# A change to a kernel

A Trainium2 kernel in Tile. Each change is traced through the code before it is run; then its result is given, and at the end why.

## The reference

~~~python
import jax, jax.numpy as jnp
from jax import lax
import numpy as np
D_MODEL = 2048
BATCH = 1
SEQ = 256
DEPTH = 1
DEC_BATCH = 8
DEC_SEQ = 4
PAST_LEN = 2048
PAGE_SIZE = 128
CONV_DIM = D_MODEL // 2
CONV_GROUPS = 8
CONV_WIDTH = 3
SG_DIM = D_MODEL // 2
SG_GROUPS = 8
SG_HEAD = SG_DIM // SG_GROUPS
CHUNK = 128
D_FF = -(-8 * D_MODEL // (3 * 256)) * 256
N_MOD = 6
EPS = 1e-6
IN_SPLITS = (CONV_DIM, CONV_DIM, CONV_DIM, SG_DIM, SG_DIM, D_MODEL, D_MODEL)
IN_COLS = sum(IN_SPLITS)
kernel_name = "hybrid_shortconv_gmlp_decoder_step"
def _rms(x, gain):
    xf = x.astype(jnp.float32)
    y = xf * lax.rsqrt(jnp.mean(xf * xf, axis=-1, keepdims=True) + EPS)
    return (y * gain.astype(jnp.float32)).astype(x.dtype)
def _layer(x, c, conv_prefix, chunk, g_mix, g_ffn, w_ada, b_ada, w_in, w_conv, g_v, w_sg, b_sg,
           w_pa, w_pb, w_out, w_ffn_in, w_ffn_out):
    n, s, _ = x.shape
    mod = (jax.nn.silu(c) @ w_ada + b_ada).reshape(n, N_MOD, 1, D_MODEL)
    sh_m, sc_m, gt_m, sh_f, sc_f, gt_f = [mod[:, i] for i in range(N_MOD)]
    h = _rms(x, g_mix) * (1 + sc_m) + sh_m
    proj = h @ w_in
    idx = np.cumsum(IN_SPLITS)[:-1].tolist()
    b_gate, c_gate, hc, u, v, ga, gb = jnp.split(proj, idx, axis=-1)
    z = c_gate * hc
    zfull = jnp.concatenate([conv_prefix.astype(z.dtype), z], axis=1)
    conv = sum(w_conv[k] * zfull[:, k:k + s] for k in range(CONV_WIDTH))
    ya = b_gate * conv
    u = jax.nn.gelu(u)
    v = _rms(jax.nn.gelu(v), g_v)
    vg = v.reshape(n, s // chunk, chunk, SG_GROUPS, SG_HEAD)
    w_causal = jnp.tril(w_sg[:, :chunk, :chunk])
    sp = jnp.einsum('gts,bnsgc->bntgc', w_causal, vg) + b_sg[:, :chunk].T[None, None, :, :, None]
    yb = u * sp.reshape(n, s, SG_DIM)
    merged = jax.nn.sigmoid(ga) * (ya @ w_pa) + jax.nn.sigmoid(gb) * (yb @ w_pb)
    x = x + gt_m * (merged @ w_out)
    h2 = _rms(x, g_ffn) * (1 + sc_f) + sh_f
    gate, up = jnp.split(h2 @ w_ffn_in, 2, axis=-1)
    x = x + gt_f * ((jax.nn.silu(gate) * up) @ w_ffn_out)
    conv_state = zfull[:, -(CONV_WIDTH - 1):]
    v_rows = vg[:, -1]
    return x, conv_state, v_rows
def setup_inputs(seed: int = 0) -> dict:
    key = jax.random.key(seed)
    ks = jax.random.split(key, 24)
    nrm = lambda k, shape, scale: jax.random.normal(k, shape, jnp.float32) * scale
    L = DEPTH
    return {
        "x_prompt": nrm(ks[0], (BATCH, SEQ, D_MODEL), 1.0),
        "x_sample": nrm(ks[1], (DEC_BATCH, DEC_SEQ, D_MODEL), 1.0),
        "state_conv": nrm(ks[2], (L, DEC_BATCH, CONV_WIDTH - 1, CONV_DIM), 1.0),
        "c_prompt": nrm(ks[3], (BATCH, D_MODEL), 1.0),
        "c_sample": nrm(ks[4], (DEC_BATCH, D_MODEL), 1.0),
        "g_mix": 1.0 + nrm(ks[5], (L, D_MODEL), 0.02),
        "g_ffn": 1.0 + nrm(ks[6], (L, D_MODEL), 0.02),
        "w_ada": nrm(ks[7], (L, D_MODEL, N_MOD * D_MODEL), 0.5 * D_MODEL ** -0.5),
        "b_ada": nrm(ks[8], (L, N_MOD * D_MODEL), 0.02),
        "w_in": nrm(ks[9], (L, D_MODEL, IN_COLS), D_MODEL ** -0.5),
        "w_conv": nrm(ks[10], (L, CONV_WIDTH, CONV_DIM), CONV_WIDTH ** -0.5),
        "g_v": 1.0 + nrm(ks[11], (L, SG_DIM), 0.02),
        "w_sg": nrm(ks[12], (L, SG_GROUPS, CHUNK, CHUNK), CHUNK ** -0.5),
        "b_sg": 1.0 + nrm(ks[13], (L, SG_GROUPS, CHUNK), 0.02),
        "w_pa": nrm(ks[14], (L, CONV_DIM, D_MODEL), CONV_DIM ** -0.5),
        "w_pb": nrm(ks[15], (L, SG_DIM, D_MODEL), SG_DIM ** -0.5),
        "w_out": nrm(ks[16], (L, D_MODEL, D_MODEL), D_MODEL ** -0.5),
        "w_ffn_in": nrm(ks[17], (L, D_MODEL, 2 * D_FF), D_MODEL ** -0.5),
        "w_ffn_out": nrm(ks[18], (L, D_FF, D_MODEL), D_FF ** -0.5),
        "g_final": 1.0 + nrm(ks[19], (D_MODEL,), 0.02),
    }
def reference(x_prompt, x_sample, state_conv, c_prompt, c_sample, g_mix, g_ffn, w_ada, b_ada,
              w_in, w_conv, g_v, w_sg, b_sg, w_pa, w_pb, w_out, w_ffn_in, w_ffn_out, g_final):
    xp, xs = x_prompt, x_sample
    conv_p, conv_s, sgv_p, sgv_s = [], [], [], []
    for l in range(DEPTH):
        params = (g_mix[l], g_ffn[l], w_ada[l], b_ada[l], w_in[l], w_conv[l], g_v[l], w_sg[l],
                  b_sg[l], w_pa[l], w_pb[l], w_out[l], w_ffn_in[l], w_ffn_out[l])
        zero_prefix = jnp.zeros((xp.shape[0], CONV_WIDTH - 1, CONV_DIM), xp.dtype)
        xp, cp, vp = _layer(xp, c_prompt, zero_prefix, CHUNK, *params)
        xs, cs, vs = _layer(xs, c_sample, state_conv[l], xs.shape[1], *params)
        conv_p.append(cp); conv_s.append(cs); sgv_p.append(vp); sgv_s.append(vs)
    y_prompt = _rms(xp, g_final)
    y_sample = _rms(xs, g_final)
    return (y_prompt, y_sample, jnp.stack(conv_p), jnp.stack(conv_s), jnp.stack(sgv_p), jnp.stack(sgv_s))
_drawn_inputs = setup_inputs
def setup_inputs(seed=0):
    import zlib
    import numpy as np
    out = dict(_drawn_inputs(seed))
    spreads = {}
    factors = {'g_ffn': 8.0, 'g_v': 7.889, 'b_sg': 24.519, 'g_final': 8.369}
    for name, (base, spread) in spreads.items():
        noise = np.random.default_rng([zlib.crc32(name.encode()), seed]).standard_normal(out[name].shape)
        drawn = base * np.exp(spread * noise) if base else spread * noise
        out[name] = __import__('jax').numpy.asarray(drawn.astype(out[name].dtype))
    for name, factor in factors.items():
        out[name] = (out[name] * factor).astype(out[name].dtype)
    return out
~~~

## The kernel

This version passes the check below. Lines that stand in the diff are not repeated here, as marked.

~~~python
import numpy as np
import concourse.bass as bass
from concourse import mybir
F32 = mybir.dt.float32
F32R = mybir.dt.float32r
ALU = mybir.AluOpType
AF = mybir.ActivationFunctionType
P = 128
D = 2048
T = 288
TP = 256
NB = 8
NS = 4
# ... lines 14 to 29 stand in the diff
    ("a5", (80, 84, 88, 92), 4, 1),
# ... lines 31 to 41 stand in the diff
    "f2": (22, 11, 1),
    "f3": (33, 11, 1),
}
def decoder_kernel(tc, d):
    nc = tc.nc
    from contextlib import ExitStack
    with ExitStack() as es:
        def pool(name, bufs=1, **kw):
            return es.enter_context(tc.tile_pool(name=name, bufs=bufs, **kw))
        pc = pool("const")
        pw = pool("wstream")
        pslot = pool("slots", SLOTS)
        ptmp = pool("tmp", 5)
        pps = pool("psum", 4, space=bass.MemoryType.PSUM)
        _body(tc, nc, d, pc, pw, pslot, ptmp, pps)
def _body(tc, nc, d, pc, pw, pslot, ptmp, pps):
    ids = [0]
    def nm(s):
        ids[0] += 1
        return f"{s}_{ids[0]}"
    def const(name, shape, dt=F32):
        return pc.tile(shape, dt, tag=name, name=name)
    def slot(dt=F32, shape=(P, T)):
        return pslot.tile(list(shape), dt, tag="s", name=nm("s"), padded_shape=[P, T])
    def tmp(dt=F32):
        return ptmp.tile([P, T], dt, tag="t", name=nm("t"))
    def psmain():
        return pps.tile([P, 512], F32, tag="main", name=nm("pm"), bufs=4)
    def psmisc():
        return pps.tile([P, 512], F32, tag="misc", name=nm("px"), bufs=3)
    V, A, G, PE, SY = nc.vector, nc.scalar, nc.gpsimd, nc.tensor, nc.sync
    ct = const("ct", [P, 16, NC])
    SY.dma_start(ct, d["c"])
    cp = const("cp", [P, C_END])
    SY.dma_start(cp, d["cpack"])
    bada = cp[:, C_BADA : C_BADA + 96]
    gmix = cp[:, C_GMIX : C_GMIX + 16]
    gffn = cp[:, C_GFFN : C_GFFN + 16]
    gfin = cp[:, C_GFIN : C_GFIN + 16]
    wconv = cp[:, C_WCONV : C_WCONV + 24].rearrange("p (m k) -> p m k", k=3)
    state = cp[:, C_STATE : C_STATE + 128].rearrange("p (m b k) -> p m b k", m=8, k=2)
# ... lines 83 to 88 stand in the diff
    ones = const("ones", [P, P])
    V.memset(ones, 1.0)
    mhalf = const("mhalf", [P, 3])
    V.memset(mhalf, -0.5)
    cs = const("cs", [P, 16, 32])
    V.memset(cs, 0.0)
    ctt = const("ctt", [P, 16, NC])
    A.activation(ctt, ct, AF.Tanh, scale=0.5)
    V.scalar_tensor_tensor(ctt, ctt, 1.0, ct, ALU.add, ALU.mult)
    V.tensor_scalar(cs[:, :, :NC], ctt, 0.5, None, ALU.mult)
    mod = const("mod", [P, 96, NC])
# ... lines 100 to 128 stand in the diff
        return ap.unsqueeze(2).to_broadcast([P, NB, NS])
    def split(a):
        hi = slot(F32R)
        A.copy(hi, a)
        lo = slot(F32R)
        V.tensor_tensor(lo, a, hi.bitcast(F32), ALU.subtract)
        return hi, lo
    def modulate(kt, rb, gm, sh0):
# ... lines 137 to 158 stand in the diff
        V.tensor_scalar(q, q, GC, 1.0, ALU.mult, ALU.add)
# ... lines 160 to 168 stand in the diff
        cur = {}
        def __init__(self, unit, blk):
# ... lines 171 to 196 stand in the diff
            if (self.blk + 1) * self.nk == 16:
# ... lines 198 to 211 stand in the diff
    class Blk(Step):
        def __init__(self, name, idx, rhs, sink):
            self.name, self.idx, self.rhs, self.sink = name, idx, rhs, sink
# ... lines 215 to 233 stand in the diff
        def run(self):
            for j in range(self.nm):
                ps = psmain()
                for k in range(self.nk):
                    wh, wl = self.parts[j * self.nk + k]
                    ah, al = self.rhs(self.k0 + k)
                    first, last = k == 0, k == self.nk - 1
                    PE.matmul(ps[:, :T], wh, ah, start=first, stop=False)
# ... lines 242 to 247 stand in the diff
        def load(self):
            pass
        split = load
        def run(self):
            self.f()
    units = {u[0]: u for u in ADA_UNITS}
    def ada(name):
        u = units[name]
# ... lines 256 to 272 stand in the diff
            V.scalar_tensor_tensor(
                gm1[:, k0:k1, :],
                mod[:, 16 + k0 : 16 + k1, :],
                1.0,
                gmix[:, k0:k1].unsqueeze(2).to_broadcast([P, k1 - k0, NC]),
                ALU.add,
                ALU.mult,
            )
            for k in range(k0, k1):
                h1[k] = modulate(k, S["rb1"], gm1, 0)
        return Do(f)
    part = {}
    def sinkA(m, ps):
        part[m] = slot()
        A.copy(part[m], ps[:, :T])
    def sinkB(m, ps):
        V.tensor_tensor(part[m], ps[:, :T], part[m], ALU.add)
    ya, yb, u2 = {}, {}, {}
    vn, wsg = {}, {}
    def sinkC(m, ps):
        a = part[m]
        V.tensor_tensor(a, ps[:, :T], a, ALU.add)
# ... lines 295 to 302 stand in the diff
        elif m >= 40:
            A.activation(a, a, AF.Tanh, scale=0.5)
        elif m >= 16:
            mix_conv(m - 16)
    def mix_conv(j):
        b, c, hc = part.pop(j), part.pop(8 + j), part.pop(16 + j)
        z = tmp()
        V.tensor_tensor(z, c, hc, ALU.mult)
        V.tensor_copy(zout[:, j, 0:2], z[:, TP - 2 : TP])
        V.tensor_copy(zout[:, j, 2:].rearrange("p (b k) -> p b k", k=2), sam(z[:, TP:])[:, :, 2:])
        zs = ptmp.tile([P, NB, 6], F32, tag="zs", name=nm("zs"), bufs=2)
        V.tensor_copy(zs[:, :, 0:2], state[:, j])
        V.tensor_copy(zs[:, :, 2:], sam(z[:, TP:]))
        o = tmp()
        w = [wconv[:, j, k : k + 1] for k in range(3)]
        V.tensor_scalar(o[:, :TP], z[:, :TP], w[2], None, ALU.mult)
        V.scalar_tensor_tensor(o[:, 1:TP], z[:, : TP - 1], w[1], o[:, 1:TP], ALU.mult, ALU.add)
        V.scalar_tensor_tensor(o[:, 2:TP], z[:, : TP - 2], w[0], o[:, 2:TP], ALU.mult, ALU.add)
        os = sam(o[:, TP:])
        V.tensor_scalar(os, zs[:, :, 2:], w[2], None, ALU.mult)
        V.scalar_tensor_tensor(os, zs[:, :, 1:5], w[1], os, ALU.mult, ALU.add)
        V.scalar_tensor_tensor(os, zs[:, :, 0:4], w[0], os, ALU.mult, ALU.add)
        V.tensor_tensor(o, o, b, ALU.mult)
        ya[j] = split(o)
# ... lines 327 to 333 stand in the diff
            SY.dma_start(t, d["gv"][:, 256 * i : 256 * i + 256])
            S["gv"].append(t)
    def v_transpose():
        rv = S["rv"]
        for i in range(4):
            for tb in range(3):
                w = 128 if tb < 2 else 32
                ps = psmisc()
                for q in range(2):
                    a = part[32 + 2 * i + q]
                    PE.transpose(ps[:w, 128 * q : 128 * q + 128], a[:, 128 * tb : 128 * tb + w], ident)
                t = slot(shape=(P, 256))
                V.scalar_tensor_tensor(
                    t[:w], ps[:w, :256], rv[:w, tb : tb + 1], S["gv"][i][:w], ALU.mult, ALU.mult
                )
                vn[tb, i] = t
                if tb == 1:
                    G.dma_start(d["o_vp"][:, 256 * i : 256 * i + 256], t)
                if tb == 2:
# ... lines 353 to 358 stand in the diff
            tv = t.rearrange("p (g t) -> p g t", g=2)
            G.tensor_tensor(tv, tv, mask.unsqueeze(1).to_broadcast([P, 2, P]), ALU.mult)
            b = slot(shape=(P, 256))
            SY.dma_start(b, d["bsg"][:, 256 * i : 256 * i + 256])
            wsg[i] = (tv, b.rearrange("p (g t) -> p g t", g=2))
        t = slot(shape=(32, 256))
        SY.dma_start(t, d["wsgs"])
# ... lines 366 to 373 stand in the diff
            ps = psmisc()
            PE.matmul(ps[:, 0:128], vn[0, i][:, sl], w[:, q, :], start=True, stop=True)
            PE.matmul(ps[:, 128:256], vn[1, i][:, sl], w[:, q, :], start=True, stop=True)
            PE.matmul(ps[:, 256:288], vn[2, i][:32, sl], wsg["s"][:, g, :], start=True, stop=True)
            t = tmp()
            V.tensor_tensor(
                t[:, :TP].rearrange("p (n t) -> p n t", n=2),
                ps[:, :TP].rearrange("p (n t) -> p n t", n=2),
                b[:, q, :].unsqueeze(1).to_broadcast([P, 2, P]),
                ALU.add,
            )
            V.tensor_tensor(
                sam(t[:, TP:]), sam(ps[:, TP:T]), b[:, q, :NS].unsqueeze(1).to_broadcast([P, NB, NS]), ALU.add
            )
# ... lines 388 to 395 stand in the diff
        V.scalar_tensor_tensor(a, a, 1.0, ps[:, :T], ALU.add, ALU.mult)
        m1[m] = a
    def sink_pb(m, ps):
        b = part.pop(56 + m)
        V.scalar_tensor_tensor(b, b, 1.0, ps[:, :T], ALU.add, ALU.mult)
        a = m1.pop(m)
        V.tensor_tensor(a, a, b, ALU.add)
        mg[m] = split(a)
    def half_gt():
        V.tensor_scalar(mod[:, 32:48, :], mod[:, 32:48, :], 0.5, None, ALU.mult)
# ... lines 406 to 421 stand in the diff
        if not up:
            S["gate"] = ps
            return
        pg = S.pop("gate")
        t = tmp()
        A.activation(t, pg[:, :T], AF.Tanh, scale=0.5)
        V.scalar_tensor_tensor(t, t, 1.0, pg[:, :T], ALU.add, ALU.mult)
        V.scalar_tensor_tensor(t, t, 0.5, ps[:, :T], ALU.mult, ALU.mult)
        act[f] = split(t)
    def sink_fo(q):
        def f(m, ps):
# ... lines 433 to 494 stand in the diff
            continue
# ... lines 496 to 504 stand in the diff
    return np.ascontiguousarray(b.transpose(2, 1, 3, 0, 4)).reshape(c // (nmt * P), P, nmt * nk * P)
def _feat(v):
    return np.ascontiguousarray(v.reshape(-1, P).T)
def kernel(**inputs):
    import concourse.bacc as _bacc
    import concourse.tile as _tile
    from concourse.bass_utils import run_bass_kernel_spmd as _run
    a = {k: np.asarray(v) for k, v in inputs.items()}
    arr = {}
    xall = np.concatenate([a["x_prompt"][0], a["x_sample"].reshape(NB * NS, D)], 0)
    arr["x"] = np.ascontiguousarray(xall.reshape(T, 16, P).transpose(2, 1, 0))
    call = np.concatenate([a["c_prompt"], a["c_sample"]], 0)
    arr["c"] = np.ascontiguousarray(call.reshape(NC, 16, P).transpose(2, 1, 0))
    wsg = a["w_sg"][0]
    tt = np.arange(P)
    mask = (tt[:, None] <= tt[None, :]).astype(np.float32)
# ... lines 521 to 526 stand in the diff
                _feat(a["b_ada"][0]),
                _feat(a["g_mix"][0]),
                _feat(a["g_ffn"][0]),
                _feat(a["g_final"]),
                a["w_conv"][0].reshape(3, 8, P).transpose(2, 1, 0).reshape(P, 24),
                a["state_conv"][0].reshape(NB, 2, 8, P).transpose(3, 2, 0, 1).reshape(P, 128),
# ... lines 533 to 538 stand in the diff
    )
    arr["gv"] = np.ascontiguousarray(np.broadcast_to(a["g_v"][0][None], (P, 1024)))
    arr["bsg"] = np.ascontiguousarray(np.broadcast_to(a["b_sg"][0].reshape(1, 1024), (P, 1024)))
    arr["wsg"] = np.ascontiguousarray(wsg.transpose(2, 0, 1)).reshape(P, 1024)
    ws4 = wsg[:, :NS, :NS].transpose(2, 0, 1)
    arr["wsgs"] = np.ascontiguousarray(np.tile(ws4, (NB, 1, NB))).reshape(32, 256)
# ... lines 545 to 553 stand in the diff
        "wC": a["w_in"][0],
        "pa": a["w_pa"][0],
        "pb": a["w_pb"][0],
        "wo": a["w_out"][0],
    }
    wfi = a["w_ffn_in"][0].reshape(D, 2, DFF // P, P)
# ... lines 560 to 567 stand in the diff
    for k, v in arr.items():
        d[k] = nc.dram_tensor(f"in_{k}", v.shape, mybir.dt.from_np(v.dtype), kind="ExternalInput").ap()
    for k, s in outs.items():
        d[k] = nc.dram_tensor(k, s, F32, kind="ExternalOutput").ap()
    with _tile.TileContext(nc) as tc:
        decoder_kernel(tc, d)
    res = _run(nc, [{f"in_{k}": v for k, v in arr.items()}], core_ids=[0]).results[0]
    y = res["o_y"].reshape(P, 16, T).transpose(2, 1, 0).reshape(T, D)
    z = res["o_z"].reshape(P, 8, 18).transpose(2, 1, 0).reshape(18, 1024)
    return (
        np.ascontiguousarray(y[:TP]).reshape(1, TP, D),
        np.ascontiguousarray(y[TP:]).reshape(NB, NS, D),
        np.ascontiguousarray(z[:2]).reshape(1, 1, 2, 1024),
        np.ascontiguousarray(z[2:]).reshape(1, NB, 2, 1024),
        np.ascontiguousarray(res["o_vp"]).reshape(1, 1, P, 8, P),
        np.ascontiguousarray(res["o_vs"]).reshape(1, NB, NS, 8, P),
    )
~~~

## The check

Each version is built for the chip and then run in the instruction-level simulator with its race detector on. The run must end, and the outputs must be finite and agree with the reference within bounds. A version can fail by a data race, a semaphore race, a deadlock, NaN or inf, wrong values, a read of memory that it has not written, or a refusal by the build. The simulator fills memory that was never written with NaN and refuses most reads of bytes that still belong to an earlier tile. Tile gives a tile its slot at its first write; tiles of one tag take their slots in the order in which the code first writes them, while other ready work may be reordered; a deadlock over slots is found when the kernel is built. The race detector takes semaphore waits and drains, with what follows from them, as order. Queue order serves between TensorE's matmuls and transposes, except in the row-tile case below; on another engine it does not order a compute instruction's write after an earlier compute instruction's read, whatever the distance. It also counts as data races, when nothing orders them, two engines on one PSUM bank and 32-partition quadrant, reads included; two matmuls from different row tiles of one tiling mode into one bank and quadrant; and two Pool instructions in which different Q7 cores both read or both write the same 16 partitions, the cores being counted from each operand's start partition. A wait on an engine's compute instruction covers its earlier compute instructions. Most reads of SBUF or PSUM bytes last written under another tensor's name are refused, padding included.

## Change 1, to the kernel above

~~~diff
--- before.py
+++ after.py
@@ -14,16 +14,21 @@
 NC = 9
 DFF = 5632
 SLOTS = 100
+RAW = 4
+SEG = 4
+SPB = 4
+FILL = 3
 GK = 0.7978845608028654
 GC = 0.044715
 EPS = 1e-6
-C_BADA, C_GMIX, C_GFFN, C_GFIN, C_WCONV, C_STATE, C_ID, C_MASK, C_MASKS, C_END = np.cumsum(
-    [0, 96, 16, 16, 16, 24, 128, 128, 128, 32]
+C_BADA, C_GMIX, C_GFFN, C_GFIN, C_WCONV, C_STATE, C_ID, C_MASK, C_MASKS, C_SEL, C_SELK, C_END = np.cumsum(
+    [0, 96, 16, 16, 16, 24, 128, 128, 128, 32, 36, 18]
 ).tolist()
 ADA_UNITS = [
-    ("aA", (16, 17, 0, 1), 1, 4),
-    ("aB", (18, 21, 2, 5), 3, 1),
-    ("aC", (24, 28, 8, 12), 4, 1),
+    ("aA", (16, 16, 0, 0), 2, 4),
+    ("aB", (18, 20, 2, 4), 2, 2),
+    ("aC", (22, 26, 6, 10), 4, 1),
+    ("aD", (30, 30, 14, 14), 2, 4),
     ("a2", (32, 36, 40, 44), 4, 1),
     ("a3", (48, 52, 56, 60), 4, 1),
     ("a4", (64, 68, 72, 76), 4, 1),
@@ -31,11 +36,12 @@
 ]
 STREAMS = {
     "wA": (0, 2, 8),
-    "wB": (2, 6, 2),
-    "wC": (8, 8, 2),
+    "wB": (2, 4, 4),
+    "wC": (6, 10, 1),
     "pa": (0, 8, 2),
     "pb": (0, 8, 2),
     "wo": (0, 16, 1),
+    "fk": (0, 4, 4),
     "fi": (0, 16, 1),
     "f0": (0, 11, 1),
     "f1": (11, 11, 1),
@@ -83,6 +89,8 @@
     ident = cp[:, C_ID : C_ID + 128]
     mask = cp[:, C_MASK : C_MASK + 128]
     masks = cp[:, C_MASKS : C_MASKS + 32]
+    sel = cp[:, C_SEL : C_SEL + 36]
+    selk = cp[:, C_SELK : C_SELK + 18]
     x = const("x", [P, 16, T])
     for i in range(4):
         SY.dma_start(x[:, 4 * i : 4 * i + 4, :], d["x"][:, 4 * i : 4 * i + 4, :])
@@ -100,29 +108,51 @@
     gm1 = const("gm1", [P, 16, NC])
     gm2 = const("gm2", [P, 16, NC])
     zout = const("zout", [P, 8, 18])
-    def token_rstd(acc, n, eps, half):
+    class SquareSum:
+        def __init__(self):
+            self.acc, self.last = None, None
+        def add(self, a):
+            q = tmp() if self.last is not None else ptmp.tile([P, T], F32, tag="acc", name=nm("acc"), bufs=1)
+            A.activation(q, a, AF.Square)
+            if self.last is not None:
+                if self.acc is None:
+                    self.acc = self.last
+                else:
+                    V.tensor_tensor(self.acc, self.acc, self.last, ALU.add)
+            self.last = q
+    def token_rstd(ss, n, half=False):
+        r = ptmp.tile([P, 3], F32, tag="r", name=nm("r"), bufs=2)
+        V.memset(r, 1.0)
         ps = psmisc()
         for tb in range(3):
             w = 128 if tb < 2 else 32
-            PE.matmul(ps[:w, tb : tb + 1], acc[:, 128 * tb : 128 * tb + w], ones[:, 0:1], start=True, stop=True)
-        r = ptmp.tile([P, 3], F32, tag="r", name=nm("r"), bufs=2)
-        for sl in ((slice(0, 128), slice(0, 2)), (slice(0, 32), slice(2, 3))):
-            V.tensor_scalar(r[sl], ps[sl], 1.0 / n, eps, ALU.mult, ALU.add)
-            G.tensor_tensor(r[sl], r[sl], mhalf[sl], ALU.pow)
-            if half:
-                V.tensor_scalar(r[sl], r[sl], 0.5, None, ALU.mult)
+            for part_, first in ((ss.acc, True), (ss.last, False)):
+                PE.matmul(
+                    ps[:w, tb : tb + 1],
+                    part_[:, 128 * tb : 128 * tb + w],
+                    ones[:, 0:1],
+                    start=first,
+                    stop=not first,
+                )
+        V.tensor_scalar(r[:, 0:2], ps[:, 0:2], 1.0 / n, EPS, ALU.mult, ALU.add)
+        V.tensor_scalar(r[:32, 2:3], ps[:32, 2:3], 1.0 / n, EPS, ALU.mult, ALU.add)
+        G.tensor_tensor(r, r, mhalf, ALU.pow)
+        if half:
+            V.tensor_scalar(r, r, 0.5, None, ALU.mult)
         return r
-    def rstd_bcast(acc):
-        r = token_rstd(acc, D, EPS, False)
+    def rstd_bcast(ss):
+        r = token_rstd(ss, D)
         ps = psmisc()
         for tb in range(3):
             w = 128 if tb < 2 else 32
-            dg = ptmp.tile([P, P], F32, tag="dg", name=nm("dg"), bufs=2)
-            V.tensor_scalar(dg[:w, :w], ident[:w, :w], r[:w, tb : tb + 1], None, ALU.mult)
-            PE.matmul(ps[:, 128 * tb : 128 * tb + w], ones[:w, :], dg[:w, :w], start=True, stop=True)
-        rb = ptmp.tile([P, T], F32, tag="rb", name=nm("rb"), bufs=1)
-        A.copy(rb, ps[:, :T])
-        return rb
+            PE.matmul(
+                ps[:, 128 * tb : 128 * tb + w],
+                r[:w, tb : tb + 1].to_broadcast([w, P]),
+                ident[:w, :w],
+                start=True,
+                stop=True,
+            )
+        return ps[:, :T]
     def sam(ap):
         return ap.rearrange("p (b s) -> p b s", s=NS)
     def bc4(ap):
@@ -137,22 +167,17 @@
         t = tmp()
         V.tensor_tensor(t, x[:, kt, :], rb, ALU.mult)
         h = tmp()
-        V.tensor_scalar(h[:, :TP], t[:, :TP], gm[:, kt, 0:1], mod[:, sh0 + kt, 0:1], ALU.mult, ALU.add)
+        A.activation(
+            h[:, :TP], t[:, :TP], AF.Identity, bias=mod[:, sh0 + kt, 0:1], scale=gm[:, kt, 0:1]
+        )
         V.tensor_tensor(sam(t[:, TP:]), sam(t[:, TP:]), bc4(gm[:, kt, 1:]), ALU.mult)
         V.tensor_tensor(sam(h[:, TP:]), sam(t[:, TP:]), bc4(mod[:, sh0 + kt, 1:]), ALU.add)
         return split(h)
     def residual(m, ps, gt0):
         t = tmp()
+        V.tensor_tensor(sam(t[:, TP:]), sam(ps[:, TP:T]), bc4(mod[:, gt0 + m, 1:]), ALU.mult)
         V.scalar_tensor_tensor(x[:, m, :TP], ps[:, :TP], mod[:, gt0 + m, 0:1], x[:, m, :TP], ALU.mult, ALU.add)
-        V.tensor_tensor(sam(t[:, TP:]), sam(ps[:, TP:T]), bc4(mod[:, gt0 + m, 1:]), ALU.mult)
         V.tensor_tensor(x[:, m, TP:], t[:, TP:], x[:, m, TP:], ALU.add)
-    def square_acc(acc, a, first):
-        if first:
-            A.activation(acc, a, AF.Square)
-        else:
-            t = tmp()
-            A.activation(t, a, AF.Square)
-            V.tensor_tensor(acc, acc, t, ALU.add)
     def gelu2(a):
         q = tmp()
         A.activation(q, a, AF.Square)
@@ -160,9 +185,8 @@
         V.tensor_tensor(q, q, a, ALU.mult)
         A.activation(q, q, AF.Tanh, scale=GK)
         V.scalar_tensor_tensor(a, q, 1.0, a, ALU.add, ALU.mult)
-    def acc_tile():
-        return ptmp.tile([P, T], F32, tag="acc", name=nm("acc"), bufs=1)
     class Step:
+        defer = False
         raw = None
         parts = None
     class Ada(Step):
@@ -171,26 +195,27 @@
             self.name, self.fb, self.nq, self.nk = unit
             self.blk = blk
         def load(self):
-            n = self.nk * 512 * self.nq
-            self.raw = pw.tile([P, n], F32, tag="raw", name=nm("raw"), bufs=3, padded_shape=[P, 2048])
+            self.ks = 2 if self.fb[0] == self.fb[1] else 1
+            n = self.nk * 512 * self.nq // self.ks
+            self.raw = pw.tile([P, n], F32, tag="raw", name=nm("raw"), bufs=RAW, padded_shape=[P, 2048])
             SY.dma_start(self.raw, d[self.name][self.blk])
         def split(self):
             pass
         def run(self):
-            w = self.nq * 128
+            w, ks = self.nq * 128, self.ks
             if self.blk == 0:
                 Ada.cur[self.name] = pps.tile([P, 512], F32, tag="ada", name=nm("ada"), bufs=1)
             acc = Ada.cur[self.name]
-            for k in range(self.nk):
-                kt = self.blk * self.nk + k
+            for k in range(self.nk // ks):
                 for j in range(4):
+                    kt = self.blk * self.nk + k * ks + j % ks
                     o = (k * 4 + j) * w
                     PE.matmul(
                         acc[32 * j : 32 * j + 32, :w],
                         cs[:, kt, :],
                         self.raw[:, o : o + w],
-                        start=(kt == 0),
-                        stop=(kt == 15),
+                        start=(kt < ks),
+                        stop=(kt >= 16 - ks),
                         tile_position=(0, 32 * j),
                         skip_group_check=True,
                     )
@@ -198,14 +223,16 @@
                 ev = ptmp.tile([P, 512], F32, tag="ev", name=nm("ev"), bufs=1)
                 A.copy(ev[:, :w], acc[:, :w])
                 ps = psmisc()
+                sl, ng = (sel, 4) if ks == 1 else (selk, 2)
+                c = ng * NC
                 for q in range(self.nq):
-                    PE.transpose(ps[:, 128 * q : 128 * q + 128], ev[:, 128 * q : 128 * q + 128], ident)
-                pv = ps.rearrange("p (q j i) -> p q j i", j=4, i=32)
-                for j in range(4):
-                    f, nq = self.fb[j], self.nq
+                    PE.matmul(ps[:, c * q : c * q + c], ev[:, 128 * q : 128 * q + 128], sl, start=True, stop=True)
+                pv = ps[:, : c * self.nq].rearrange("p (q j i) -> p q j i", j=ng, i=NC)
+                for j in range(ng):
+                    f, nq = self.fb[j * ks], self.nq
                     V.tensor_tensor(
                         mod[:, f : f + nq, :],
-                        pv[:, :nq, j, :NC],
+                        pv[:, :, j, :],
                         bada[:, f : f + nq].unsqueeze(2).to_broadcast([P, nq, NC]),
                         ALU.add,
                     )
@@ -215,19 +242,21 @@
             self.k0, self.nk, self.nm = STREAMS[name]
         def load(self):
             n = self.nk * self.nm * 128
-            self.raw = pw.tile([P, n], F32, tag="raw", name=nm("raw"), bufs=3, padded_shape=[P, 2048])
+            self.raw = pw.tile([P, n], F32, tag="raw", name=nm("raw"), bufs=RAW, padded_shape=[P, 2048])
             SY.dma_start(self.raw, d[self.name][self.idx])
         def split(self):
+            if self.parts is not None:
+                return
             n = self.nk * self.nm
-            nseg = -(-n // 8)
+            nseg = -(-n // SEG)
             per = -(-n // nseg)
             self.parts = []
             for s in range(0, n, per):
                 e = min(n, s + per)
                 w = (e - s) * 128
-                hi = pw.tile([P, w], F32R, tag="hi", name=nm("hi"), bufs=3, padded_shape=[P, 1024])
+                hi = pw.tile([P, w], F32R, tag="hi", name=nm("hi"), bufs=SPB, padded_shape=[P, SEG * 128])
                 A.copy(hi, self.raw[:, s * 128 : e * 128])
-                lo = pw.tile([P, w], F32R, tag="lo", name=nm("lo"), bufs=3, padded_shape=[P, 1024])
+                lo = pw.tile([P, w], F32R, tag="lo", name=nm("lo"), bufs=SPB, padded_shape=[P, SEG * 128])
                 V.tensor_tensor(lo, self.raw[:, s * 128 : e * 128], hi.bitcast(F32), ALU.subtract)
                 for i in range(e - s):
                     self.parts.append((hi[:, i * 128 : i * 128 + 128], lo[:, i * 128 : i * 128 + 128]))
@@ -242,6 +271,23 @@
                     PE.matmul(ps[:, :T], wh, al, start=False, stop=False)
                     PE.matmul(ps[:, :T], wl, ah, start=False, stop=last)
                 self.sink(self.idx * self.nm + j, ps)
+    class KBlk(Blk):
+        def run(self):
+            if self.idx == 0:
+                S["kps"] = [psmain() for _ in range(self.nm)]
+            nb = 16 // self.nk
+            for k in range(self.nk):
+                ah, al = self.rhs(self.idx * self.nk + k)
+                first, last = self.idx + k == 0, self.idx == nb - 1 and k == self.nk - 1
+                for j in range(self.nm):
+                    ps = S["kps"][j]
+                    wh, wl = self.parts[k * self.nm + j]
+                    PE.matmul(ps[:, :T], wh, ah, start=first, stop=False)
+                    PE.matmul(ps[:, :T], wh, al, start=False, stop=False)
+                    PE.matmul(ps[:, :T], wl, ah, start=False, stop=last)
+            if self.idx == nb - 1:
+                for j, ps in enumerate(S.pop("kps")):
+                    self.sink(j, ps)
     class Do(Step):
         def __init__(self, f):
             self.f = f
@@ -256,17 +302,11 @@
         return [Ada(u, b) for b in range(16 // u[3])]
     S = {}
     def norm1():
-        acc = acc_tile()
-        for i in range(4):
-            q = pw.tile([P, 4 * T], F32, tag="raw", name=nm("sq"), bufs=3, padded_shape=[P, 2048])
-            A.activation(q, x[:, 4 * i : 4 * i + 4, :].rearrange("p a b -> p (a b)"), AF.Square)
-            V.tensor_tensor(q[:, : 2 * T], q[:, : 2 * T], q[:, 2 * T :], ALU.add)
-            if i == 0:
-                V.tensor_tensor(acc, q[:, :T], q[:, T : 2 * T], ALU.add)
-            else:
-                V.tensor_tensor(acc, acc, q[:, :T], ALU.add)
-                V.tensor_tensor(acc, acc, q[:, T : 2 * T], ALU.add)
-        S["rb1"] = rstd_bcast(acc)
+        ss = SquareSum()
+        for k in range(16):
+            ss.add(x[:, k, :])
+        S["rb1"] = ptmp.tile([P, T], F32, tag="rb", name=nm("rb"), bufs=1)
+        A.copy(S["rb1"], rstd_bcast(ss))
     h1 = {}
     def mk_h1(k0, k1):
         def f():
@@ -295,8 +335,8 @@
         if 32 <= m < 40:
             gelu2(a)
             if m == 32:
-                S["accv"] = acc_tile()
-            square_acc(S["accv"], a, m == 32)
+                S["accv"] = SquareSum()
+            S["accv"].add(a)
         elif 24 <= m < 32:
             gelu2(a)
             u2[m - 24] = a
@@ -327,7 +367,7 @@
         if j == 7:
             G.dma_start(d["o_z"], zout)
     def v_stats():
-        S["rv"] = token_rstd(S["accv"], 4096.0, EPS, True)
+        S["rv"] = token_rstd(S["accv"], 4096, True)
         S["gv"] = []
         for i in range(4):
             t = slot(shape=(P, 256))
@@ -353,6 +393,7 @@
                     G.dma_start(d["o_vs"][:, 256 * i : 256 * i + 256], t[:32])
         for k in range(32, 40):
             part.pop(k)
+    def sg_load():
         for i in range(4):
             t = slot(shape=(P, 256))
             SY.dma_start(t, d["wsg"][:, 256 * i : 256 * i + 256])
@@ -366,8 +407,8 @@
         tv = t.rearrange("p (g t) -> p g t", g=8)
         G.tensor_tensor(tv, tv, masks[:32].unsqueeze(1).to_broadcast([32, 8, 32]), ALU.mult)
         wsg["s"] = tv
-    def spatial():
-        for g in range(8):
+    def spatial(g):
+        def f():
             i, q = g // 2, g % 2
             sl = slice(128 * q, 128 * q + 128)
             w, b = wsg[i]
@@ -388,8 +429,11 @@
             V.scalar_tensor_tensor(t, t, 0.5, u2[g], ALU.mult, ALU.mult)
             yb[g] = split(t)
             part.pop(24 + g)
-        vn.clear()
-        wsg.clear()
+            if q:
+                wsg.pop(i)
+                for tb in range(3):
+                    vn.pop((tb, i))
+        return Do(f)
     m1, mg = {}, {}
     def sink_pa(m, ps):
         a = part.pop(40 + m)
@@ -406,16 +450,19 @@
     def sink_wo(m, ps):
         residual(m, ps, 32)
         if m == 0:
-            S["acc2"] = acc_tile()
-        square_acc(S["acc2"], x[:, m, :], m == 0)
+            S["acc2"] = SquareSum()
+        S["acc2"].add(x[:, m, :])
     h2 = {}
     def norm2():
         V.scalar_tensor_tensor(
             gm2, mod[:, 64:80, :], 1.0, gffn.unsqueeze(2).to_broadcast([P, 16, NC]), ALU.add, ALU.mult
         )
-        rb = rstd_bcast(S["acc2"])
-        for k in range(16):
-            h2[k] = modulate(k, rb, gm2, 48)
+        S["rb2"] = rstd_bcast(S["acc2"])
+    def mk_h2(k0, k1):
+        def f():
+            for k in range(k0, k1):
+                h2[k] = modulate(k, S["rb2"], gm2, 48)
+        return Do(f)
     act = {}
     def sink_fi(i, ps):
         f, up = i // 2, i % 2
@@ -433,62 +480,67 @@
             residual(m, ps, 80)
             if q == 3:
                 if m == 0:
-                    S["acc3"] = acc_tile()
-                square_acc(S["acc3"], x[:, m, :], m == 0)
+                    S["acc3"] = SquareSum()
+                S["acc3"].add(x[:, m, :])
+                A.activation(x[:, m, :], x[:, m, :], AF.Copy, scale=gfin[:, m : m + 1])
         return f
     def finish():
         rb = rstd_bcast(S["acc3"])
-        for i in range(4):
-            for k in range(4 * i, 4 * i + 4):
-                V.scalar_tensor_tensor(x[:, k, :], x[:, k, :], gfin[:, k : k + 1], rb, ALU.mult, ALU.mult)
-            SY.dma_start(d["o_y"][:, 4 * i : 4 * i + 4, :], x[:, 4 * i : 4 * i + 4, :])
-    def weave(main, side, every, start=0):
-        out, side = [], list(side)
+        for i in range(8):
+            v = x[:, 2 * i : 2 * i + 2, :]
+            V.tensor_tensor(v, v, rb.unsqueeze(1).to_broadcast([P, 2, T]), ALU.mult)
+            SY.dma_start(d["o_y"][:, 2 * i : 2 * i + 2, :], v)
+    def weave(main, side, a, b):
+        out, n = [], len(side)
+        done = 0
         for i, s in enumerate(main):
             out.append(s)
-            if i >= start and (i - start) % every == every - 1 and side:
-                out.append(side.pop(0))
-        return out + side
+            want = n if i >= b else max(0, (i - a + 1) * n // (b - a + 1))
+            out += side[done:want]
+            done = max(done, want)
+        return out
     rh1 = h1.__getitem__
     steps = [Do(norm1)] + ada("aA") + [mk_h1(0, 2)]
-    aB = ada("aB")
     wA = [Blk("wA", i, rh1, sinkA) for i in range(9)]
-    for i in range(8):
-        steps += [wA[i]] if i < 7 else []
-        steps += aB[2 * i : 2 * i + 2]
-    steps += [mk_h1(2, 8)] + wA[7:]
-    wB = [Blk("wB", i, rh1, sinkB) for i in range(36)]
-    seq = weave(wB, ada("aC"), 2)
-    cut = seq.index(wB[33])
-    steps += seq[:cut] + [mk_h1(8, 16)] + seq[cut:]
+    wA[0].defer = True
+    wB = [Blk("wB", i, rh1, sinkB) for i in range(18)]
+    steps += weave(wA, ada("aB") + [mk_h1(2, 6)], 0, 5)
+    steps += weave(wB, ada("aC") + ada("aD") + [mk_h1(6, 16)], 0, 12)
     def wC(m0, m1):
-        return [Blk("wC", i, rh1, sinkC) for i in range(m0 // 2, m1 // 2)]
+        return [Blk("wC", i, rh1, sinkC) for i in range(m0, m1)]
     steps2 = wC(32, 40) + wC(24, 26) + [Do(v_stats)] + wC(26, 28) + [Do(v_transpose)] + wC(28, 32)
-    steps2 += wC(0, 2) + wC(8, 10) + wC(16, 18) + [Do(spatial)]
-    for j in range(2, 8, 2):
-        steps2 += wC(j, j + 2) + wC(8 + j, 10 + j) + wC(16 + j, 18 + j)
-    steps2 += wC(40, 72)
+    for j in range(8):
+        steps2 += wC(j, j + 1) + wC(8 + j, 9 + j) + wC(16 + j, 17 + j)
+    steps2.append(Do(sg_load))
+    steps2 += weave(wC(40, 72), [spatial(g) for g in range(8)], 4, 24)
     steps2 += [Blk("pa", i, ya.__getitem__, sink_pa) for i in range(8)]
     steps2 += [Blk("pb", i, yb.__getitem__, sink_pb) for i in range(8)]
-    steps += weave(steps2, ada("a2") + [Do(half_gt)] + ada("a3") + ada("a4"), 1, 4)
-    steps += [Blk("wo", i, mg.__getitem__, sink_wo) for i in range(16)]
-    steps.append(Do(norm2))
+    wo = [Blk("wo", i, mg.__getitem__, sink_wo) for i in range(16)]
+    side = ada("a2") + [Do(half_gt)] + ada("a3") + ada("a4")
+    steps += weave(steps2 + wo, side, 2, len(steps2) + 12)
+    a5 = ada("a5")
+    steps += a5[:FILL] + [Do(norm2)]
     def ffin(q):
-        return [Blk("fi", i, h2.__getitem__, sink_fi) for i in range(22 * q, 22 * q + 22)]
+        fi = [Blk("fi", i - 4, h2.__getitem__, lambda j, ps: sink_fi(j + 4, ps)) for i in range(max(4, 22 * q), 22 * q + 22)]
+        return fi
     def ffout(q):
         return [Blk(f"f{q}", i, act.__getitem__, sink_fo(q)) for i in range(16)]
-    steps += weave(ffin(0), ada("a5"), 1)
+    fk = [KBlk("fk", i, h2.__getitem__, sink_fi) for i in range(4)]
+    fk[0].defer = True
+    steps += [Do(fk[0].split), mk_h2(0, 4), fk[0], mk_h2(4, 8), fk[1], mk_h2(8, 12), fk[2], mk_h2(12, 16), fk[3]]
+    steps += weave(ffin(0), a5[FILL:], 0, 16)
     for q in range(3):
         nxt = ffin(q + 1)
         steps += nxt[:2] + ffout(q) + nxt[2:]
     steps += ffout(3) + [Do(finish)]
-    AHEAD = 3
+    AHEAD = RAW
     n = len(steps)
     stream = [s for s in steps if not isinstance(s, Do)]
     pos = {id(s): i for i, s in enumerate(stream)}
     for s in stream[:AHEAD]:
         s.load()
-    stream[0].split()
+    blks = [s for s in stream if isinstance(s, Blk)]
+    nxt, cur = 0, 0
     for s in steps:
         if isinstance(s, Do):
             s.run()
@@ -496,9 +548,17 @@
         i = pos[id(s)]
         if i + AHEAD < len(stream):
             stream[i + AHEAD].load()
-        if i + 1 < len(stream):
-            stream[i + 1].split()
+        while (
+            nxt < len(blks)
+            and blks[nxt].raw is not None
+            and nxt <= cur + 1
+            and not (blks[nxt].defer and blks[nxt] is not s)
+        ):
+            blks[nxt].split()
+            nxt += 1
         s.run()
+        if isinstance(s, Blk):
+            cur += 1
 def _pack(w, k0, nk, nmt):
     c = w.shape[1]
     b = w[k0 * P : (k0 + nk) * P].reshape(nk, P, c // (nmt * P), nmt, P)
@@ -521,6 +581,12 @@
     r = np.arange(32)
     masks = np.zeros((P, 32), np.float32)
     masks[:32] = (r[:, None] // NS == r[None, :] // NS) & (r[:, None] <= r[None, :])
+    sel = np.zeros((P, 36), np.float32)
+    selk = np.zeros((P, 18), np.float32)
+    for j in range(4):
+        for i in range(NC):
+            sel[32 * j + i, NC * j + i] = 1
+            selk[32 * j + i, NC * (j // 2) + i] = 1
     arr["cpack"] = np.ascontiguousarray(
         np.concatenate(
             [
@@ -533,6 +599,8 @@
                 np.eye(P, dtype=np.float32),
                 mask,
                 masks,
+                sel,
+                selk,
             ],
             1,
         )
@@ -545,9 +613,15 @@
     wada = a["w_ada"][0]
     for name, fb, nq, nk in ADA_UNITS:
         w = nq * P
-        s = np.stack([wada[:, f * P : f * P + w] for f in fb], 1)
-        s = s.reshape(16 // nk, nk, P, 4 * w).transpose(0, 2, 1, 3)
-        arr[name] = np.ascontiguousarray(s).reshape(16 // nk, P, nk * 4 * w)
+        cols = [wada[:, f * P : f * P + w].reshape(16, P, w) for f in fb]
+        if fb[0] == fb[1]:
+            s = np.stack([c[j % 2 :: 2] for j, c in enumerate(cols)], 2)
+            nk //= 2
+        else:
+            s = np.stack(cols, 2)
+        nb = s.shape[0] // nk
+        s = s.reshape(nb, nk, P, 4 * w).transpose(0, 2, 1, 3)
+        arr[name] = np.ascontiguousarray(s).reshape(nb, P, nk * 4 * w)
     src = {
         "wA": a["w_in"][0],
         "wB": a["w_in"][0],
@@ -560,8 +634,12 @@
     src["fi"] = np.ascontiguousarray(wfi.transpose(0, 2, 1, 3)).reshape(D, 2 * DFF)
     for q in range(4):
         src[f"f{q}"] = a["w_ffn_out"][0]
+    fk = src["fi"][:, : 4 * P].reshape(4, 4, P, 4 * P).transpose(0, 2, 1, 3)
+    arr["fk"] = np.ascontiguousarray(fk).reshape(4, P, 16 * P)
+    src["fi"] = src["fi"][:, 4 * P :]
     for name, (k0, nk, nmt) in STREAMS.items():
-        arr[name] = _pack(src[name], k0, nk, nmt)
+        if name != "fk":
+            arr[name] = _pack(src[name], k0, nk, nmt)
     outs = {"o_y": (P, 16, T), "o_z": (P, 8, 18), "o_vp": (P, 1024), "o_vs": (32, 1024)}
     nc = _bacc.Bacc("TRN2", target_bir_lowering=False, num_devices=1)
     d = {}
~~~

### Trace

1. Hunks in order.
- Constants: RAW=4, SEG=4, SPB=4, FILL=3; `cpack` gains `sel` (36 columns) and `selk` (18).
- ADA_UNITS: aA and aD split K over tile pairs (ks=2); aB nq 2, aC new offsets.
- STREAMS: wB k 2..5, wC k 6..15, new fk.
- SquareSum: tags "acc" (bufs 1) and "t" (bufs 5).
- token_rstd: memset of r, two-matmul groups, one Pool pow.
- rstd_bcast: broadcast lhsT, returns a "misc" PSUM view.
- modulate: ScalarE Identity with pointer scale and bias. residual: reordered.
- Ada: raw bufs 4, start/stop by ks, selector matmuls instead of transposes.
- Blk.split: hi/lo [P,512], bufs 4. KBlk: four "main" tiles.
- norm1, sinks, sg_load, spatial(g), norm2/mk_h2, sink_fo, finish, weave, the driver loop, host packing.

2. Space. raw goes from 3×8192 to 4×8192 bytes (+8192). hi and lo go from 2×3×4096=24576 to 2×4×2048=16384 (−8192). dg is dropped (−1024), cp gains 216 bytes. The net is slightly smaller. PSUM stays main 4 + misc 3 + ada 1 = 8 banks.

3. Raw prefetch. The driver first loads `stream[:AHEAD]` with AHEAD=RAW=4, filling four slots. At step i it traces `stream[i + AHEAD].load()` before `s.run()`. The old code had AHEAD=3 with bufs=3, the same relation. The load i+4 needs a free raw slot, which is there at the latest once the raws up to i are released, each read by its split or by its Ada matmuls. The DMA is on SY alone. Does any reader of raw i depend on a later SY DMA? The gv, wsg and bsg loads are traced in Do steps after load i+4 of earlier steps, whose raws are released by steps traced before the Do. For deferred wA0 (stream 4): split comes at its own step, after load 8 is traced, on ScalarE and VectorE, needing only hi/lo slots. No cycle passes through SY.

4. hi/lo slots. wA has n=16 parts, nseg 4: four hi and four lo tiles, all four slots. Splitting block cur+1 before block cur runs asks for slots held by cur. Cur's matmuls read hi tiles already written. wA: parts j*2+k, hi0 covers j=0,1. Split cur+1 is traced first on ScalarE; its hi0 waits for PE to finish j=0,1 of cur. PE j needs a main slot, 4 available, freed by sinks on ScalarE or VectorE. wA has nm=8: j=4 needs ps0 evacuated by `A.copy(part[m], ...)`. Split cur+1's hi2 needs cur's j=4,5 done, which needs sinkA of j=0,1. In traced order that sink comes after the hi2 copy on ScalarE, but the tags differ ("s" against "hi") and ready work may be reordered. The sink is ready while hi2 has no slot, so the scheduler can place it first. The old code had wA at 2 segments with 3 bufs: next segment 1 needed cur's segment 0 (j 0..3), which needed no evacuation of cur. The new case depends on reordering; sinkA's `slot()` is first written after only earlier "s" writes (h1 splits and the parts of earlier sinks), which do not wait on the hi tiles of split cur+1. The cycle opens.

5. Are weights needing h1 that is not yet built? wB reads k 2..5; mk_h1(2,6) sits in the wA weave: n=9, b=5, all side placed at i=5. wC needs k 6..15, mk_h1(6,16) is placed at wB i=12. aB nk=2 gives 8 blocks, aC 16, aD 4. Mod coverage: aA 16,17,0,1; aB 18-21, 2-5; aC 22-29, 6-13; aD 30,31,14,15. Complete.

6. ks=2 Ada. aA block 0: k=0,1; j=0,2 take kt 0,2; j=1,3 take kt 1,3. start at kt<2, stop at kt≥14, each in its own quadrant. Host `c[j%2::2]` matches; n=4·512·2/2=2048 = nk/2·4·256. `selk[32j+i, NC*(j//2)+i]` sums j=0,1 and j=2,3; `fb[j*ks]` gives 16 and 0. Rows 9..31 of ev are zeros, since cs is memset and all 32 rows are written. Widths 144 and 36 fit a bank; each selector matmul is its own group.

7. token_rstd groups: tb0 start then accumulate, tb1 start then accumulate, sequentially, so a later start clears only finished groups. r is fully memset, so the Pool pow over all of r reads written bytes; both operands start at partition 0.

8. SquareSum slots. add 0: q0 in "acc", last=q0. add 1: q1 tmp, acc=q0, last=q1. add 2: acc+=q1. Final sum acc+last is right. `last` holds a "t" slot until token_rstd. For accv: last from m=39 lives through wC(24,26): two gelu2, one tmp each, released; four other slots suffice. For acc2: last until norm2, only Ada steps between. Between adds, last lives across a residual tmp. With "acc" bufs 1, each acc is released before the next is written.

9. rb2 in misc PSUM through 16 modulates. Misc users meanwhile: fk and mk_h2 only; a5[:3] do not finish a unit. Readers of rb are all VectorE. a4 ends at wo i≤12 of the weave. No bank pairing of two engines.

10. KBlk. fk0 takes four main tiles, held until fk3. Its parts fill four hi slots; split of fk1 is traced at fk0's step, needs fk0's matmuls k=0..3, which need h2[0..3], traced earlier. At fk1's step split fk2; at fk3's step split fi0, waiting on fk3's matmuls only. Blks order: fk0 is deferred, `Do(fk[0].split)` needs raw: fk0 follows three a5 steps and wo15, so it is loaded at wo15's step (i+4). Its parts are set, so the later split returns; nxt advances at fk0. Host fk layout (idx, p, k, j·128) matches `parts[k*nm+j]`. Sinks 0..3 are gate, up, gate, up. fi idx i−4, sink j+4 correct; 88−4=84 blocks.

11. Slot count "s", 100. After wA: part 72 + h1[0..5] 12 = 84. mk_h1(6,16) at wB i=12 adds 20: h1 total 32. h1[0,1] are last read by wA8, releasing 4, giving 72+28=100. h1[2..5] (8) release at wB17. mk_h1(6,16) fits exactly at 100. After wB: 92. v_stats adds gv 4: 96. v_transpose: vn 12; per i three tiles, then part 32+2i, 33+2i release. i=0: 99→97; gv0 releases →96. i=1: 99→96; i=2, i=3 likewise, ending 96, which is 64 part + 20 h1 + 12 vn. mix_conv: b, c, hc read into tmps, three released, two taken: ends 88. sg_load adds 9: 97. spatial(0): u2 is read before split, releases 1, takes 2: 98; g=1: 99 peak, minus 5: 94. Falling afterwards. During pa, h1 is free. The vn tiles feed output DMAs only, which complete.

12. At the 100 point: does the last h1 slot need anything traced later? All 100 are available once wA8 ran, traced earlier. Closed.

13. Operands. The zero-step broadcast as stationary `r[:w, tb:tb+1].to_broadcast([w, P])`: out[m,n]=r[n], correct; the Trainium skill does not say whether a zero step is allowed there. `AF.Copy` with pointer scale and no bias; Identity with pointer bias and scale is listed as allowed in "ScalarE: Activation LUTs". finish takes one PSUM input. In sink_fo the gfin scale follows the Square on the same tile, tracked by Tile; q=3 is the last residual. half_gt precedes wo, as a2 is early in the weave; a5 completes before ffout(0).

14. Weighing. Values, coverage and slot counts close. The riskiest points are the wA split-ahead of step 4, closed by sinks using a different tag, the exact 100 slots, and the broadcast stationary operand. The forecast is a pass, with a build deadlock the next likeliest outcome.

Verdict before the run: it passes the check (chance of passing: 62 in 100).

### Result

The version passed the check.

## Why change 1 passed

A near version gave wrong values:

~~~text
output 0 (1, 256, 2048): relative error 2.786e+00 (under 2e-2 is asked for); farthest at (0, 138, 1131): -406.8702392578125 for -22.554529190063477
output 1 (8, 4, 2048): relative error 1.534e-06 (under 2e-2 is asked for); farthest at (6, 2, 504): 52.7501335144043 for 52.7499885559082
output 2 (1, 1, 2, 1024): relative error 7.775e-07 (under 2e-2 is asked for); farthest at (0, 0, 0, 660): 3.5651090145111084 for 3.5651144981384277
output 3 (1, 8, 2, 1024): relative error 6.788e-07 (under 2e-2 is asked for); farthest at (0, 7, 1, 512): 7.810096740722656 for 7.810105800628662
[cut]
~~~

From that version to this one (the hunks that bear on the fault; 16 others are left out):

~~~diff
--- before.py
+++ after.py
@@ -123,7 +125,7 @@
         V.memset(r, 1.0)
         ps = psmisc()
-        for part_, first in ((ss.acc, True), (ss.last, False)):
-            for tb in range(3):
-                w = 128 if tb < 2 else 32
+        for tb in range(3):
+            w = 128 if tb < 2 else 32
+            for part_, first in ((ss.acc, True), (ss.last, False)):
                 PE.matmul(
                     ps[:w, tb : tb + 1],
@@ -132,5 +134,4 @@
                     start=first,
                     stop=not first,
-                    skip_group_check=True,
                 )
         V.tensor_scalar(r[:, 0:2], ps[:, 0:2], 1.0 / n, EPS, ALU.mult, ALU.add)
~~~

The easiest place to break is `token_rstd`: three two-matmul groups share one "misc" bank, columns 0, 1 and 2 of `ps`. The line that holds is the loop order, `for tb in range(3):` outside `for part_, first in ((ss.acc, True), (ss.last, False)):`. Each group finishes before the next `start`.

The rule comes from the Trainium skill, "PSUM — Partial Sum Buffer". A starting matmul clears the written-bits of the whole bank on the quadrants it writes, and a later non-starting matmul overwrites where the bit is clear. The earlier kernel was safe because each column was one matmul with `start=True, stop=True`.

The near version swapped the loops and set `skip_group_check=True`.
- tb=1's start (128 partitions) cleared column 0.
- tb=2's start (32 partitions) cleared column 1 in quadrant 0.
- The `ss.last` pass then overwrote `ss.acc` for tokens 0..127 and 128..159, so their sums covered one tile and rstd came out too large.
- Tokens 160..255 and the 32 sample tokens summed correctly.

The message names no instruction, but it fits this pattern. Output 0 is worst at token 138, inside 128..159. Output 1 (samples) and output 2 (tokens 254, 255) agree to about 1e-6. Neither version was run on the chip.

The trace in hindsight. Step 7 decided it: a later start "clears only finished groups". Step 14 left that loop order out of its riskiest points.

False steps:
- Step 9, "Misc users meanwhile: fk and mk_h2 only": fk takes `psmain()` tiles and mk_h2 only reads `rb2`, so no misc tile is allocated in that span.
- Step 11, "The vn tiles feed output DMAs only": `spatial` matmuls read all twelve, and only tb 1 and 2 feed DMAs.

The counts 84, 100, 92, 96, 88, 97, 99 and 94 recount correctly.

Step 4 rested on the scheduler reordering the sinks, and step 13 left the zero-step stationary operand open. The pass settles both, and the 100-slot fit, for build and simulator; the chip is not run.

To carry over. When a change turns single matmuls into multi-matmul groups in different columns of one PSUM bank, run the loop order by hand. No `start=True` may fall between another group's first and last matmul on a shared quadrant, above all where `skip_group_check=True` is set.
